# A change to a kernel

A Trainium2 kernel in Tile. Each change is traced through the code before it is run; then its result is given, and at the end why.

## The inputs

From the reference program:

~~~python
D_MODEL = 1024
BATCH = 1
SEQ = 1024
DEPTH = 1
FOX_HEADS = 8
FOX_DIM = 64
FOX_W = FOX_HEADS * FOX_DIM
DSA_HEADS = 8
DSA_DIM = 64
DSA_W = DSA_HEADS * DSA_DIM
IDX_HEADS = 8
IDX_DIM = 64
TOPK_MAX = 256
D_FF = 2816
QB = 128
ALPHA = (2.0 * DEPTH) ** 0.25
BETA = (8.0 * DEPTH) ** -0.25
LN_EPS = 1e-5
NEG_INF = -1e30
IDX_SCALE = (IDX_HEADS ** -0.5) * (IDX_DIM ** -0.5)
IN_WIDTHS = (FOX_W, FOX_W, FOX_W, FOX_HEADS,
             DSA_W, DSA_W, DSA_W, IDX_HEADS * IDX_DIM, IDX_DIM, IDX_HEADS,
             D_MODEL, D_MODEL)
IN_SCALES = (1.0, 1.0, BETA, 1.0,
             1.0, 1.0, BETA, 1.0, 1.0, 1.0,
             1.0, 1.0)
N_IN = sum(IN_WIDTHS)
kernel_name = "fox_dsa_gated_hybrid_deepnorm"
_drawn_inputs = setup_inputs
def setup_inputs(seed: int = 0) -> dict:
    key = jax.random.key(seed)
    keys = jax.random.split(key, 32)
    f32 = jnp.float32
    def nrm(k, shape, fan_in, scale=1.0):
        return jax.random.normal(k, shape, f32) * (scale * fan_in ** -0.5)
    x = jax.random.normal(keys[0], (BATCH, SEQ, D_MODEL), f32)
    in_keys = jax.random.split(keys[1], len(IN_WIDTHS))
    w_in = jnp.concatenate(
        [nrm(kk, (DEPTH, D_MODEL, w), D_MODEL, s)
         for kk, w, s in zip(in_keys, IN_WIDTHS, IN_SCALES)], axis=-1)
    b_forget = jax.random.uniform(keys[2], (DEPTH, FOX_HEADS), f32, 1.0, 6.0)
    w_branch_a = nrm(keys[3], (DEPTH, FOX_W, D_MODEL), FOX_W)
    w_branch_b = nrm(keys[4], (DEPTH, DSA_W, D_MODEL), DSA_W)
    w_out = nrm(keys[5], (DEPTH, D_MODEL, D_MODEL), D_MODEL, BETA)
    ln1_g = 1.0 + 0.02 * jax.random.normal(keys[6], (DEPTH, D_MODEL), f32)
    ln1_b = 0.02 * jax.random.normal(keys[7], (DEPTH, D_MODEL), f32)
    w_ffn_in = nrm(keys[8], (DEPTH, D_MODEL, 2 * D_FF), D_MODEL, BETA)
    w_ffn_out = nrm(keys[9], (DEPTH, D_FF, D_MODEL), D_FF, BETA)
    ln2_g = 1.0 + 0.02 * jax.random.normal(keys[10], (DEPTH, D_MODEL), f32)
    ln2_b = 0.02 * jax.random.normal(keys[11], (DEPTH, D_MODEL), f32)
    return {"x": x, "w_in": w_in, "b_forget": b_forget,
            "w_branch_a": w_branch_a, "w_branch_b": w_branch_b, "w_out": w_out,
            "ln1_g": ln1_g, "ln1_b": ln1_b,
            "w_ffn_in": w_ffn_in, "w_ffn_out": w_ffn_out,
            "ln2_g": ln2_g, "ln2_b": ln2_b}
def setup_inputs(seed=0):
    import zlib
    import numpy as np
    out = dict(_drawn_inputs(seed))
    spreads = {}
    factors = {'ln1_g': 2.732, 'ln1_b': 2.854, 'ln2_g': 2.926, 'ln2_b': 2.83}
    for name, (base, spread) in spreads.items():
        noise = np.random.default_rng([zlib.crc32(name.encode()), seed]).standard_normal(out[name].shape)
        drawn = base * np.exp(spread * noise) if base else spread * noise
        out[name] = __import__('jax').numpy.asarray(drawn.astype(out[name].dtype))
    for name, factor in factors.items():
        out[name] = (out[name] * factor).astype(out[name].dtype)
    return out
~~~

## The kernel

This version passes the check below.

~~~python
from contextlib import ExitStack
from itertools import chain
import concourse.bass as bass
import concourse.tile as tile
from concourse import mybir
from concourse._compat import with_exitstack
F32 = mybir.dt.float32
F32R = mybir.dt.float32r
BF = mybir.dt.bfloat16
I32 = mybir.dt.int32
AF = mybir.ActivationFunctionType
OP = mybir.AluOpType
AX = mybir.AxisListType
PS = bass.MemoryType.PSUM
DR = bass.MemoryType.DRAM
L = 1024
D = 1024
KT = 8
H = 8
NB = 8
FC = 22
ALPHA = 2.0 ** 0.25
LN_EPS = 1e-5
NEG = -1e30
SENT = -3e38
BIG = 2.0 ** 100
TOPK = 256
IDXT = 7
LAG = 2
W = (1, 1, 1, 1)
PW = 512
BIS = ((7, 6, 5),)
IDX_SCALE = (8 ** -0.5) * (64 ** -0.5)
NMM, NT = 2, 2
AHEAD, LASTC = 4, 6
NG = (1, 1, 2, 2, 2, 2, 2, 4)
ORDER = (3, 0, 2, 1)
PHB, PLB = 3, 3
A1 = (1, 2, 2, 2)
VD, LEAD, KSEL = 4, 5, 31
C_FQ, C_FK, C_FV, C_DQ, C_DK, C_DV, C_IQ, C_GA, C_GB, C_MISC = 0, 4, 8, 12, 16, 20, 24, 28, 36, 44
@with_exitstack
def trunk_kernel(ctx: ExitStack, tc: tile.TileContext, xT, xn, wt, wbr, wout, wfi, wfo,
                 lnp, bf, alq, alk, out):
    nc = tc.nc
    te, dve, act, pool, sp = nc.tensor, nc.vector, nc.scalar, nc.gpsimd, nc.sync
    def open_pool(name, bufs=1, **kw):
        s = ExitStack()
        p = s.enter_context(tc.tile_pool(name=name, bufs=bufs, reuse_waits="tile", **kw))
        return p, s
    cst, _c = open_pool("cst")
    ctx.enter_context(_c)
    dram, _d = open_pool("dram", space=DR)
    ctx.enter_context(_d)
    wp, _w = open_pool("wp")
    ctx.enter_context(_w)
    xm, _x = open_pool("xm")
    def f(ap):
        return ap.bitcast(F32)
    jp = wp.tile([128, 128], I32, name="jp", tag="wraw", bufs=2)
    pool.iota(jp, pattern=[[1, 128]], base=0, channel_multiplier=-1)
    identf = cst.tile([128, 128], F32, name="identf")
    dve.tensor_scalar(identf, jp, 0.0, None, op0=OP.is_equal)
    identb = cst.tile([128, 128], BF, name="identb")
    dve.tensor_copy(identb, identf)
    cmask = cst.tile([128, 128], BF, name="cmask")
    dve.tensor_scalar(cmask, jp, 0.0, NEG, op0=OP.is_gt, op1=OP.mult)
    sgn = cst.tile([128, 6, 8], F32, name="sgn")
    wab = cst.tile([128, 6, 8], F32, name="wab")
    epsb = cst.tile([128, 1], F32, name="epsb")
    dve.memset(epsb, LN_EPS)
    def load_w(src, hi=None, lo=None):
        raw = wp.tile([128, 1024], F32, name="wraw", tag="wraw", bufs=2)
        sp.dma_start(raw, src)
        if hi is None:
            hi = wp.tile([128, 1024], F32R, name="whi", tag="whi", bufs=2)
            lo = wp.tile([128, 1024], F32R, name="wlo", tag="wlo", bufs=2)
        act.activation(hi, raw, AF.Copy)
        pool.tensor_tensor(lo, raw, f(hi), op=OP.subtract)
        return hi, lo
    def mm3(ps, terms, first=True, last=True):
        n = len(terms)
        for i, (ah, al, bh, bl) in enumerate(terms):
            te.matmul(ps, ah, bh, start=(first and i == 0), stop=False)
            te.matmul(ps, al, bh, start=False, stop=False)
            te.matmul(ps, ah, bl, start=False, stop=(last and i == n - 1))
    XH = [xm.tile([128, KT, 512], F32R, name=f"xh{h}", tag="x", bufs=4) for h in range(2)]
    XL = [xm.tile([128, KT, 512], F32R, name=f"xl{h}", tag="x", bufs=4) for h in range(2)]
    def proj_half(ps, w, half, m=128, c0=0, n=512):
        hi, lo = w
        mm3(ps, [(hi[:, k * 128:k * 128 + m], lo[:, k * 128:k * 128 + m],
                  XH[half][:, k, c0:c0 + n], XL[half][:, k, c0:c0 + n]) for k in range(KT)])
    psA, _psA = open_pool("psA", space=PS)
    def ps_mm():
        return psA.tile([128, 512], F32, name="mm", tag="mm", bufs=NMM)
    def ps_s(nch):
        return psA.tile([128, nch, 512], F32, name="S", tag=f"S{nch}", bufs=1)
    odr = [dram.tile([4, 128, L], F32, name=f"odr{b}") for b in range(2)]
    gdr = [dram.tile([8, 128, L], F32, name=f"gdr{b}") for b in range(2)]
    mdr = dram.tile([8, 128, L], F32, name="mdr")
    fbd = dram.tile([H, 8, L], F32, name="fbd")
    ald = dram.tile([H, 2, L], F32, name="ald")
    alkd = dram.tile([2, L], F32, name="alkd")
    ydr = [dram.tile([128, D], F32, name=f"ydr{t}") for t in range(NB)]
    hdr = [dram.tile([2, 128, 512], F32, name=f"hdr{c}") for c in range(FC)]
    mk, _mk = open_pool("mk")
    SM = {i: mk.tile([128, 128 * (i + 1)], F32, name=f"sm{i}") for i in range(2, 8)}
    stk, _stk = open_pool("stk")
    idx, _idx = open_pool("idx")
    def load_raw(src):
        raw = wp.tile([128, 1024], F32, name="wraw", tag="wraw", bufs=2)
        sp.dma_start(raw, src)
        return raw
    def split_w(raw, eng):
        hi = wp.tile([128, 1024], F32R, name="whi", tag="whi", bufs=2)
        lo = wp.tile([128, 1024], F32R, name="wlo", tag="wlo", bufs=2)
        act.activation(hi, raw, AF.Copy)
        eng.tensor_tensor(lo, raw, f(hi), op=OP.subtract)
        return hi, lo
    rawm = load_raw(wt[C_MISC])
    for h in range(2):
        for k in range(KT):
            xr = idx.tile([128, 512], F32, name="xr", tag=("t4", "r")[k % 2], bufs=(4, 3)[k % 2])
            sp.dma_start(xr, xT[k][:, h * 512:h * 512 + 512])
            act.activation(XH[h][:, k, :], xr, AF.Copy)
            dve.tensor_tensor(XL[h][:, k, :], xr, f(XH[h][:, k, :]), op=OP.subtract)
            if h == 0 and k == 0:
                whm, wlm = split_w(rawm, dve)
        if h == 0:
            raw0 = load_raw(wt[C_IQ])
    ik1 = idx.tile([128, L], F32R, name="ik1")
    ik2 = idx.tile([128, L], F32R, name="ik2")
    iwT = idx.tile([8, L], F32, name="iwT", tag="t4", bufs=4)
    bft = cst.tile([128, 1], F32, name="bft")
    sp.dma_start(bft[32:40], bf)
    z = idx.tile([128, L], F32, name="z", tag="t4", bufs=4)
    for h in range(2):
        s = slice(h * 512, h * 512 + 512)
        ps = ps_mm()
        proj_half(ps, (whm, wlm), h)
        act.activation(ik1[64:128, s], ps[64:128], AF.Copy)
        dve.tensor_tensor(ik2[64:128, s], ps[64:128], f(ik1[64:128, s]), op=OP.subtract)
        act.activation(iwT[0:8, s], ps[0:8], AF.Copy, scale=IDX_SCALE)
        dve.tensor_scalar(z[32:40, s], ps[32:40], bft[32:40], None, op0=OP.add)
    sp.dma_start(f(ik1[0:64]), f(ik1[64:128]))
    sp.dma_start(f(ik2[0:64]), f(ik2[64:128]))
    pw = psA.tile([128, 6, 8], F32, name="pw", tag="T", bufs=NT)
    for b in range(6):
        te.transpose(pw[:, b, :], iwT[0:8, (b + 2) * 128:(b + 3) * 128], identf[0:8, 0:8])
    act.activation(wab, pw, AF.Abs)
    act.activation(sgn, pw, AF.Sign)
    R = slice(32, 40)
    def t4(name):
        return idx.tile([128, L], F32, name=name, tag="t4", bufs=4)
    e = t4("e")
    act.activation(e[R], z[R], AF.Abs)
    act.activation(e[R], e[R], AF.Exp, scale=-1.0)
    u = t4("u")
    dve.tensor_scalar(u[R], e[R], 1.0, None, op0=OP.add)
    ln = t4("ln")
    act.activation(ln[R], u[R], AF.Ln)
    dve.scalar_tensor_tensor(e[R], u[R], 1.0, e[R], op0=OP.subtract, op1=OP.subtract)
    act.activation(u[R], ln[R], AF.Exp, scale=-1.0)
    dve.tensor_tensor(e[R], e[R], u[R], op=OP.mult)
    dve.tensor_tensor(ln[R], ln[R], e[R], op=OP.subtract)
    dve.scalar_tensor_tensor(z[R], z[R], 0.0, ln[R], op0=OP.min, op1=OP.subtract)
    one = idx.tile([128, 128], F32, name="one")
    dve.memset(one, 1.0)
    cs = e
    for b in range(NB):
        s = slice(b * 128, b * 128 + 128)
        dve.tensor_tensor_scan(cs[R, s], one[R], z[R, s], 0.0, op0=OP.mult, op1=OP.add)
    tot = cst.tile([128, NB], F32, name="tot")
    off = cst.tile([128, NB], F32, name="off")
    dve.tensor_copy(tot[R], cs[R].rearrange("p (b t) -> p b t", b=NB)[:, :, 127])
    dve.tensor_tensor_scan(off[R], one[R, :NB], tot[R], 0.0, op0=OP.mult, op1=OP.add)
    dve.tensor_tensor(off[R], off[R], tot[R], op=OP.subtract)
    dve.tensor_tensor(cs[R].rearrange("p (b t) -> p b t", b=NB),
                      cs[R].rearrange("p (b t) -> p b t", b=NB),
                      off[R][:, :, None].to_broadcast([8, NB, 128]), op=OP.add)
    rr = [idx.tile([128, L], F32R, name=f"rr{i}", tag="t4", bufs=4) for i in range(2)]
    act.activation(rr[0][R], cs[R], AF.Copy)
    dve.tensor_tensor(rr[1][R], cs[R], f(rr[0][R]), op=OP.subtract)
    sp.dma_start(fbd[:, 0, :], f(rr[0][R]))
    sp.dma_start(fbd[:, 1, :], f(rr[1][R]))
    r2 = [idx.tile([128, L], F32R, name=f"r2{i}", tag="t4", bufs=4) for i in range(2)]
    for i in range(2):
        act.activation(r2[i][R], f(rr[i][R]), AF.Copy, scale=-1.0)
        sp.dma_start(fbd[:, 6 + i, :], f(r2[i][R]))
    on = idx.tile([128, L], F32R, name="on", tag="t4", bufs=4)
    act.activation(on[R], cs[R], AF.Copy, scale=0.0, bias=1.0)
    for r in (2, 3, 4, 5):
        sp.dma_start(fbd[:, r, :], f(on[R]))
    ar = idx.tile([128, L], F32, name="ar", tag="t4", bufs=4)
    sp.dma_start(ar[0:16], alq)
    sp.dma_start(ar[32:34], alk)
    arr = idx.tile([128, L], F32R, name="arr", tag="t4", bufs=4)
    act.activation(arr[0:16], ar[0:16], AF.Copy)
    act.activation(arr[32:34], ar[32:34], AF.Copy)
    sp.dma_start(ald.rearrange("h r t -> (h r) t"), f(arr[0:16]))
    sp.dma_start(alkd, f(arr[32:34]))
    for c in range(4):
        w = split_w(raw0, pool) if c == 0 else load_w(wt[C_IQ + c])
        iq = [idx.tile([128, 768], F32R, name="iq", tag="iq", bufs=4) for _ in range(2)]
        for q, (half, c0, n, d0) in enumerate(((0, 256, 256, 0), (1, 0, 512, 256))):
            ps = ps_mm()
            proj_half(ps[:, :n], w, half, c0=c0, n=n)
            for a in range(2):
                src = ps[a * 64:a * 64 + 64, :n]
                t = iq[a][:, d0:d0 + n]
                act.activation(t[0:64], src, AF.Copy)
                dve.tensor_tensor(t[64:128], src, f(t[0:64]), op=OP.subtract)
        for a in range(2):
            h = 2 * c + a
            for i in range(2, 8):
                n = 128 * (i + 1)
                nch = 1 if n <= 512 else 2
                m = n // nch
                if nch == 1 and i == 2:
                    S = [psA.tile([128, 512], F32, name="S", tag="O", bufs=1)]
                elif i == IDXT:
                    S = [psA.tile([128, 512], F32, name="S", tag="T", bufs=NT) for _ in range(2)]
                else:
                    S = [ps_s(nch)]
                lq = iq[a][:, (i - 2) * 128:(i - 1) * 128]
                r = idx.tile([128, L], F32, name="r", tag="r", bufs=3)
                rv = r[:, :n].rearrange("p (a b) -> p a b", a=nch)
                for x in range(nch):
                    o = S[x][:, :m] if len(S) == nch == 2 else (S[0][:, x, :m] if nch == 2 or i == 3 else S[0][:, :m])
                    te.matmul(o, lq, ik1[:, x * m:x * m + m], start=True, stop=False)
                    te.matmul(o, lq, ik2[:, x * m:x * m + m], start=False, stop=True)
                    if len(S) == nch:
                        act.activation(rv[:, x], o, AF.Relu, scale=wab[:, i - 2, h:h + 1])
                if len(S) < nch:
                    act.activation(rv, S[0][:, :, :m], AF.Relu, scale=wab[:, i - 2, h:h + 1])
                if h == 0:
                    dve.tensor_scalar(SM[i], r[:, :n], sgn[:, i - 2, h:h + 1], None, op0=OP.mult)
                else:
                    dve.scalar_tensor_tensor(SM[i], r[:, :n], sgn[:, i - 2, h:h + 1], SM[i],
                                             op0=OP.mult, op1=OP.add)
    for i in range(2, 8):
        dg = SM[i][:, i * 128:]
        pool.affine_select(dg, dg, pattern=[[-1, 128]], base=0, channel_multiplier=1,
                           compare_op=OP.is_ge, fill=NEG)
    _idx.close()
    def select_by_max(i):
        for _ in range(TOPK // 8):
            m8 = mk.tile([128, 8], F32, name="m8", tag="m8", bufs=2)
            dve.max(m8, SM[i])
            dve.match_replace(SM[i], m8, SM[i], SENT)
        dve.tensor_scalar(SM[i], SM[i], SENT, -BIG, op0=OP.not_equal, op1=OP.mult)
    def select_by_bisection(blocks, tag):
        nb = len(blocks)
        def st(n, dt=I32):
            return mk.tile([128, nb], dt, name=f"{n}{tag}")
        u, mp, nt, a, u1, v1, t = (st(n) for n in ("u", "mp", "nt", "a", "u1", "v1", "t"))
        s, thr, k = (st(n, F32) for n in ("s", "thr", "k"))
        for x, i in enumerate(blocks):
            dve.memset(thr[:, x:x + 1], float(2 * TOPK - 1 - 128 * (i + 1)))
        def count(bias):
            for x, i in enumerate(blocks):
                j = at.tile([128, L], BF, name="junk", tag="junk", bufs=1)
                act.activation(j[:, :128 * (i + 1)], SM[i], AF.Sign, bias=bias(x), accum_out=s[:, x:x + 1])
            dve.tensor_tensor(a, s, thr, op=OP.is_ge)
        count(lambda x: 0.0)
        dve.tensor_scalar(u, a, 31, None, op0=OP.logical_shift_left)
        dve.tensor_scalar(mp, a, 1, None, op0=OP.subtract)
        dve.tensor_scalar(mp, mp, 0x7FFFFFFF, None, op0=OP.bitwise_and)
        for b in range(30, -1, -1):
            dve.scalar_tensor_tensor(nt, u, 1 << b, mp, op0=OP.bitwise_or, op1=OP.bitwise_xor)
            count(lambda x: f(nt)[:, x:x + 1])
            dve.scalar_tensor_tensor(u, a, b, u, op0=OP.logical_shift_left, op1=OP.bitwise_or)
        dve.tensor_scalar(u1, u, 0xFFFF, None, op0=OP.bitwise_and)
        dve.tensor_scalar(u1, u1, 1, None, op0=OP.add)
        dve.tensor_scalar(t, u, 16, None, op0=OP.logical_shift_right)
        dve.tensor_scalar(v1, u1, 16, None, op0=OP.logical_shift_right)
        dve.tensor_tensor(t, t, v1, op=OP.add)
        dve.tensor_scalar(u1, u1, 0xFFFF, None, op0=OP.bitwise_and)
        dve.scalar_tensor_tensor(u1, t, 16, u1, op0=OP.logical_shift_left, op1=OP.bitwise_or)
        dve.tensor_scalar(mp, mp, -0x80000000, None, op0=OP.bitwise_xor)
        dve.tensor_tensor(v1, u1, mp, op=OP.bitwise_xor)
        for x, i in enumerate(blocks):
            j = at.tile([128, L], BF, name="junk", tag="junk", bufs=1)
            dve.tensor_scalar(j[:, :128 * (i + 1)], SM[i], f(v1)[:, x:x + 1], 0.0, op0=OP.is_ge, op1=OP.add,
                              accum_out=s[:, x:x + 1])
        dve.tensor_scalar(a, s, float(TOPK), None, op0=OP.is_ge)
        dve.tensor_scalar(a, a, 31, 31, op0=OP.logical_shift_left, op1=OP.arith_shift_right)
        dve.tensor_tensor(v1, u, u1, op=OP.bitwise_xor)
        dve.tensor_tensor(v1, v1, a, op=OP.bitwise_and)
        dve.tensor_tensor(v1, v1, u, op=OP.bitwise_xor)
        dve.tensor_tensor(v1, v1, mp, op=OP.bitwise_xor)
        dve.tensor_scalar(t, v1, 0x7FFFFFFF, None, op0=OP.bitwise_and)
        dve.tensor_scalar(k, f(t), 2.0 ** -126, None, op0=OP.is_ge)
        dve.tensor_tensor(k, k, f(v1), op=OP.mult)
        for x, i in enumerate(blocks):
            S, ki, ci = SM[i], k[:, x:x + 1], s[:, x:x + 1]
            j = at.tile([128, L], BF, name="junk", tag="junk", bufs=1)
            dve.tensor_scalar(j[:, :128 * (i + 1)], S, ki, 0.0, op0=OP.is_gt, op1=OP.add, accum_out=ci)
            dve.tensor_scalar(ci, ci, -1.0, float(TOPK), op0=OP.mult, op1=OP.add)
            for c in range(0, 128 * (i + 1), 512):
                m = min(512, 128 * (i + 1) - c)
                Sc = S[:, c:c + m]
                e = at.tile([128, 512], BF, name="e", tag="e")[:, :m]
                cum = at.tile([128, 512], F32, name="cum", tag="cum")[:, :m]
                dve.tensor_scalar(e, Sc, ki, None, op0=OP.is_equal)
                dve.tensor_tensor_scan(cum, e, e, 0.0, op0=OP.add, op1=OP.max)
                dve.scalar_tensor_tensor(e, cum, ci, e, op0=OP.is_le, op1=OP.mult)
                if c + m < 128 * (i + 1):
                    dve.tensor_tensor(ci, ci, cum[:, m - 1:m], op=OP.subtract)
                dve.scalar_tensor_tensor(Sc, Sc, ki, e, op0=OP.is_gt, op1=OP.add)
                dve.tensor_scalar(Sc, Sc, BIG, BIG, op0=OP.mult, op1=OP.subtract)
    at, _at = open_pool("at")
    def proj_steps(ps, w, half):
        hi, lo = w
        for k in range(KT):
            mm3(ps, [(hi[:, k * 128:k * 128 + 128], lo[:, k * 128:k * 128 + 128],
                      XH[half][:, k], XL[half][:, k])], k == 0, k == KT - 1)
            yield
    def gate(br, c):
        w = load_w(wt[(C_GA, C_GB)[br] + c])
        for h in range(2):
            ps = ps_mm()
            yield from proj_steps(ps, w, h)
            g = at.tile([128, 512], F32, name="g", tag="g", bufs=2)
            act.activation(g, ps, AF.Tanh, scale=0.5)
            sp.dma_start(gdr[br][c, :, h * 512:h * 512 + 512], g)
    def project(br, pr, made):
        qc, kc, vc = ((C_FQ, C_FK, C_FV), (C_DQ, C_DK, C_DV))[br]
        T = [[stk.tile([128, L], F32R, name=nm, tag=nm, bufs=3) for nm in ("Q1", "K1", "Q2", "K2")]
             for _ in range(2)]
        w = load_w(wt[qc + pr])
        for h in range(2):
            s = slice(h * 512, h * 512 + 512)
            ps = ps_mm()
            yield from proj_steps(ps, w, h)
            for a in range(2):
                Q1 = T[a][0]
                src = ps[a * 64:a * 64 + 64]
                act.activation(Q1[0:64, s], src, AF.Copy, scale=0.125)
                dve.scalar_tensor_tensor(Q1[64:128, s], src, 0.125, f(Q1[0:64, s]),
                                         op0=OP.mult, op1=OP.subtract)
        w = load_w(wt[kc + pr])
        for h in range(2):
            s = slice(h * 512, h * 512 + 512)
            ps = ps_mm()
            yield from proj_steps(ps, w, h)
            for a in range(2):
                K1, K2 = T[a][1], T[a][3]
                src = ps[a * 64:a * 64 + 64]
                act.activation(K1[0:64, s], src, AF.Copy)
                dve.tensor_tensor(K2[0:64, s], src, f(K1[0:64, s]), op=OP.subtract)
        for a in range(2):
            hd = 2 * pr + a
            Q1, K1, Q2, K2 = T[a]
            sp.dma_start(f(Q2[0:64]), f(Q1[0:64]))
            sp.dma_start(f(K1[64:128]), f(K1[0:64]))
            if br == 0:
                sp.dma_start(f(Q2[64:68]), fbd[hd, 0:4])
                sp.dma_start(f(K2[64:68]), fbd[hd, 4:8])
            else:
                sp.dma_start(f(Q2[64:66]), ald[hd])
                sp.dma_start(f(K2[64:66]), alkd)
        V = [at.tile([128, NB, 128], F32R, name="V", tag="V", bufs=3) for _ in range(2)]
        made += [t + [v] for t, v in zip(T, V)]
        w = load_w(wt[vc + pr])
        vT = []
        def turn_v(h):
            tv = ps_mm().rearrange("p (t c) -> p t c", t=4)
            for t in range(4):
                te.transpose(tv[:, t, :], vT[h][:, t * 128:t * 128 + 128], identf)
            for a in range(2):
                src = tv[:, :, a * 64:a * 64 + 64]
                hv = V[a][:, h * 4:h * 4 + 4, 0:64]
                act.activation(hv, src, AF.Copy)
                dve.tensor_tensor(V[a][:, h * 4:h * 4 + 4, 64:128], src, f(hv), op=OP.subtract)
        for h in range(2):
            ps = ps_mm()
            for k, _ in enumerate(proj_steps(ps, w, h)):
                if h and k == VD:
                    turn_v(0)
                yield
            vT.append(at.tile([128, 512], F32, name="vT", tag="g", bufs=2))
            act.activation(vT[h], ps, AF.Copy)
        late.append(lambda: turn_v(1))
    def weigh(br, G, P, Q1, K1, Q2, K2):
        nb = 4 if br == 0 else 2
        if True:
            for i in (2 * G, 2 * G + 1):
                n = 128 * (i + 1)
                nn = max(n, 256)
                nch = 1 if n <= 512 else 2
                m = nn // nch
                S = ps_s(nch)
                qs = slice(i * 128, i * 128 + 128)
                diag = br == 0 or i < 2
                d0 = i * 128 - (nch - 1) * m
                for x in range(nch):
                    ks = slice(x * m, x * m + m)
                    te.matmul(S[:, x, :m], Q1[:, qs], K1[:, ks], start=True, stop=False)
                    if diag and x == nch - 1:
                        te.matmul(S[:, x, d0:d0 + 128], identb, cmask, start=False, stop=False)
                    te.matmul(S[:, x, :m], Q2[:64 + nb, qs], K2[:64 + nb, ks], start=False, stop=True)
                m = n // nch
                Sv = S[:, :nch, :m]
                p = at.tile([128, L], F32, name="p", tag="p", bufs=4)[:, :n]
                pv = p.rearrange("p (a b) -> p a b", a=nch)
                st = at.tile([128, 4], F32, name="st", tag="st", bufs=6)
                if diag:
                    dve.tensor_reduce(st[:, 1:2], Sv, axis=AX.XY, op=OP.max, negate=True)
                    act.activation(pv, Sv, AF.Exp, bias=st[:, 1:2], accum_out=st[:, 2:3])
                else:
                    dve.tensor_tensor_reduce(pv, Sv, SM[i].rearrange("p (a b) -> p a b", a=nch), 1.0, SENT,
                                             op0=OP.add, op1=OP.max, accum_out=st[:, 0:1])
                    dve.tensor_scalar(st[:, 1:2], st[:, 0:1], -1.0, None, op0=OP.mult)
                    act.activation(p, p, AF.Exp, bias=st[:, 1:2], accum_out=st[:, 2:3])
                dve.reciprocal(st[:, 3:4], st[:, 2:3])
                for c in range(0, n, PW):
                    pc = p[:, c:min(n, c + PW)]
                    pool.tensor_scalar(pc, pc, st[:, 3:4], 1.0, op0=OP.mult, op1=OP.mult)
                P.append(p)
                yield
    def average(br, hd, G, P, V):
        if True:
            O = psA.tile([128, 256], F32, name="O", tag="O", bufs=1)
            def turn(y):
                T = psA.tile([128, 512], F32, name="T", tag="T", bufs=NT)
                ph = at.tile([128, 512], F32R, name="ph", tag="ph", bufs=PHB)
                pl = at.tile([128, 512], F32R, name="pl", tag="pl", bufs=PLB)
                last = y == G
                blocks = [(1, 0, 0), (2, 0, 1), (3, 1, 1)] if last else \
                    [(0, 0, 0), (1, 0, 1), (2, 1, 0), (3, 1, 1)]
                if last:
                    blocks = [(2, 0, 0), (3, 0, 1), (1, 1, 1)]
                    c = 128
                    pool.memset(f(ph[:, 0:128]), 0.0)
                    pool.memset(f(pl[:, 0:128]), 0.0)
                else:
                    c = 0
                for s, jj, qq in blocks:
                    j = 2 * y + jj
                    te.transpose(T[:, s * 128:s * 128 + 128], P[qq][:, j * 128:j * 128 + 128], identf)
                act.activation(ph[:, c:], T[:, c:], AF.Copy)
                dve.tensor_tensor(pl[:, c:], T[:, c:], f(ph[:, c:]), op=OP.subtract)
                return last, ph, pl
            def gather(y, last, ph, pl):
                for jj in range(2):
                    j = 2 * y + jj
                    r0 = ((1 - jj) if last else jj) * 256
                    te.matmul(O, V[:, j, :], ph[:, r0:r0 + 256], start=(j == 0), stop=False)
                    te.matmul(O, V[:, j, :], pl[:, r0:r0 + 256], start=False, stop=(last and jj == 1))
            ready = []
            for y in range(G + 1):
                ready.append(turn(y))
                yield
                if len(ready) > LAG:
                    gather(y - LAG, *ready.pop(0))
                    if y < G or ready:
                        yield
            while ready:
                gather(G + 1 - len(ready), *ready.pop(0))
                if ready:
                    yield
            o = at.tile([64, 256], F32, name="o", tag="o", bufs=3)
            act.activation(o, O[64:128], AF.Copy)
            dve.tensor_tensor(o, O[0:64], o, op=OP.add)
            r0 = (hd % 2) * 64
            sp.dma_start(odr[br][hd // 2, r0:r0 + 64, G * 256:G * 256 + 256], o)
            yield
    def branch(br, oh, ol, emit):
        for k in range(4):
            raw = bp.tile([128, L], F32, name="oraw", tag="oraw", bufs=2)
            sp.dma_start(raw, odr[br][k])
            act.activation(oh[k], raw, AF.Copy)
            dve.tensor_tensor(ol[k], raw, f(oh[k]), op=OP.subtract)
        for c in range(8):
            if c % 2 == 0:
                wh, wl = load_w(wbr[br, c // 2])
            b0 = (c % 2) * 512
            for h in range(2):
                s = slice(h * 512, h * 512 + 512)
                g = bp.tile([128, 512], F32, name="g", tag="g", bufs=4)
                sp.dma_start(g, gdr[br][c, :, s])
                ps = ps_b()
                mm3(ps, [(wh[:, b0 + k * 128:b0 + k * 128 + 128], wl[:, b0 + k * 128:b0 + k * 128 + 128],
                          oh[k][:, s], ol[k][:, s]) for k in range(4)])
                dve.scalar_tensor_tensor(g, g, 1.0, ps, op0=OP.add, op1=OP.mult)
                emit(c, h, g)
            if c % 2:
                k = br * 4 + c // 2
                load_w(wout[k * 128:k * 128 + 128], WOH[k], WOL[k])
    gates = [gate(br, c) for br in range(2) for c in range(8)]
    units = [[] for _ in range(8)]
    late = []
    def filler():
        count = 0
        for n in range(8):
            for g in [gates.pop(0) for _ in range(NG[n])] + \
                    ([project(*divmod(n + 1, 4), units[n + 1])] if n < 7 else []):
                for _ in g:
                    count += 1
                    if late and count >= VD:
                        late.pop()()
                    yield
                count = 0
        while late:
            late.pop()()
    total = [16 * g + (48 if n < 7 else 0) for n, g in enumerate(NG)]
    done = [0]
    def fill(work, upto):
        while done[0] < upto:
            done[0] += 1
            next(work, None)
    def scores(k, P):
        n, a, G = todo[k]
        return weigh(n // 4, G, P, *units[n][a][:4])
    todo = [(n, a, G) for n in range(8) for a in range(2) for G in ORDER]
    order = tc.manual_schedule(engines={te.engine})
    order.__enter__()
    for _ in project(0, 0, units[0]):
        pass
    work = filler()
    P = []
    for _ in scores(0, P):
        fill(work, done[0] + LEAD)
    lead = done[0]
    for k, (n, a, G) in enumerate(todo):
        Pn = []
        ahead = scores(k + 1, Pn) if k < 63 else iter(())
        back = average(n // 4, 2 * (n % 4) + a, G, P, units[n][a][4])
        nb = 2 * (G + 1)
        slots = [back] * nb
        slots.insert(A1[G], ahead)
        slots.insert(0, ahead)
        if k == KSEL:
            for blocks in BIS:
                select_by_bisection(blocks, blocks[0])
            for i in range(2, 8):
                if not any(i in blocks for blocks in BIS):
                    select_by_max(i)
        at0 = done[0]
        part = sum(W[g] for _, _, g in todo[8 * n:k + 1])
        goal = sum(total[:n]) + total[n] * part // (2 * sum(W)) + lead * (64 - k) // 64
        for x, g in enumerate(slots):
            next(g, None)
            fill(work, at0 + (goal - at0) * (x + 1) // len(slots))
        for g in (ahead, back):
            for _ in g:
                pass
        P = Pn
    for _ in work:
        pass
    order.__exit__(None, None, None)
    _at.close()
    _psA.close()
    psB, _psB = open_pool("psB", space=PS)
    def ps_b():
        return psB.tile([128, 512], F32, name="ob", tag="ob", bufs=6)
    _stk.close()
    _mk.close()
    bp, _bp = open_pool("bp")
    wo, _wo = open_pool("wo", side="right")
    WOH, WOL = [], []
    for k in range(KT):
        WOH.append(wo.tile([128, D], F32R, name=f"woh{k}"))
        WOL.append(wo.tile([128, D], F32R, name=f"wol{k}"))
    OA = [xm.tile([128, 4, L], F32R, name=f"oa{x}", tag="x", bufs=4) for x in range(2)]
    MH, ML = [], []
    for h in range(2):
        MH.append(xm.tile([128, KT, 512], F32R, name=f"mh{h}", tag="x", bufs=4))
        ML.append(xm.tile([128, KT, 512], F32R, name=f"ml{h}", tag="x", bufs=4))
    OB = [[bp.tile([128, L], F32R, name=f"ob{x}{k}") for k in range(4)] for x in range(2)]
    def emit_b(c, h, g):
        m = bp.tile([128, 512], F32, name="m", tag="m", bufs=2)
        sp.dma_start(m, mdr[c, :, h * 512:h * 512 + 512])
        dve.tensor_tensor(g, g, m, op=OP.add)
        act.activation(MH[h][:, c], g, AF.Copy, scale=0.5)
        dve.scalar_tensor_tensor(ML[h][:, c], g, 0.5, f(MH[h][:, c]), op0=OP.mult, op1=OP.subtract)
    branch(0, [OA[0][:, k] for k in range(4)], [OA[1][:, k] for k in range(4)],
           lambda c, h, g: sp.dma_start(mdr[c, :, h * 512:h * 512 + 512], g))
    branch(1, OB[0], OB[1], emit_b)
    _bp.close()
    order = tc.manual_schedule(engines={te.engine})
    order.__enter__()
    fin, _fin = open_pool("fin")
    Y = [fin.tile([128, D], F32, name=f"y{t}") for t in range(NB)]
    for t in range(NB):
        sp.dma_start(Y[t], xn[t * 128:t * 128 + 128])
    def ln_vec(pool_, i):
        v = pool_.tile([128, D], F32, name=f"ln{i}")
        sp.dma_start(v, lnp[i:i + 1].to_broadcast([128, D]))
        return v
    def add_half(y, ns, ps, bs, n):
        dve.scalar_tensor_tensor(y[:, ns], y[:, ns], ALPHA, ps, op0=OP.mult, op1=OP.add)
        dve.bn_stats(bs[:, n, :], y[:, ns])
    def layer_norm(pool_, y, bs, g, b, spread=False):
        mv = pool_.tile([128, 6], F32, name="mv", tag="mv", bufs=2)
        dve.bn_aggr(mv[:, 0:2], bs)
        act.activation(mv[:, 2:3], mv[:, 1:2], AF.Sqrt, bias=epsb)
        dve.reciprocal(mv[:, 3:4], mv[:, 2:3])
        dve.tensor_scalar(mv[:, 4:5], mv[:, 1:2], LN_EPS, mv[:, 3:4], op0=OP.add, op1=OP.mult)
        dve.scalar_tensor_tensor(mv[:, 5:6], mv[:, 4:5], -0.5, mv[:, 3:4], op0=OP.mult, op1=OP.mult)
        dve.scalar_tensor_tensor(mv[:, 4:5], mv[:, 5:6], 1.5, mv[:, 3:4], op0=OP.add, op1=OP.mult)
        for n in range(2):
            ns = slice(n * 512, n * 512 + 512)
            dve.scalar_tensor_tensor(y[:, ns], y[:, ns], mv[:, 0:1], g[:, ns], op0=OP.subtract, op1=OP.mult)
            if spread:
                act.activation(y[:, ns], y[:, ns], AF.Copy, scale=mv[:, 4:5])
                pool.tensor_tensor(y[:, ns], y[:, ns], b[:, ns], op=OP.add)
            else:
                dve.scalar_tensor_tensor(y[:, ns], y[:, ns], mv[:, 4:5], b[:, ns], op0=OP.mult, op1=OP.add)
            yield ns
    def turn_x1(t):
        out = []
        for q in range(2):
            tp = psB.tile([128, 4, 128], F32, name="tp", tag="tp", bufs=2)
            for k in range(4):
                te.transpose(tp[:, k, :], Y[t][:, (q * 4 + k) * 128:(q * 4 + k) * 128 + 128], identf)
            out.append(tp)
        return out
    x0h = xm.tile([128, KT, 512], F32R, name="x0h", tag="x", bufs=4)
    x0l = xm.tile([128, KT, 512], F32R, name="x0l", tag="x", bufs=4)
    x1h = xm.tile([128, KT, 512], F32R, name="x1h", tag="x", bufs=4)
    x1l = xm.tile([128, KT, 512], F32R, name="x1l", tag="x", bufs=4)
    B11, B21 = ((x0h[:, q * 4:q * 4 + 4], x0l[:, q * 4:q * 4 + 4]) for q in range(2))
    B22, T1 = ((x1h[:, q * 4:q * 4 + 4], x1l[:, q * 4:q * 4 + 4]) for q in range(2))
    def first_half(t):
        s = slice(t * 128, t * 128 + 128)
        for tp, (h, l) in zip(turn_x1(t), (B11, B21)):
            act.activation(h[:, :, s], tp, AF.Copy)
            dve.tensor_tensor(l[:, :, s], tp, f(h[:, :, s]), op=OP.subtract)
    g1, b1 = ln_vec(fin, 0), ln_vec(fin, 1)
    for t in range(NB):
        half, c0 = divmod(t * 128, 512)
        bs = fin.tile([128, 2, 6], F32, name="bs", tag="bs", bufs=2)
        for n in range(2):
            ns = slice(n * 512, n * 512 + 512)
            ps = ps_b()
            mm3(ps, [(MH[half][:, k, c0:c0 + 128], ML[half][:, k, c0:c0 + 128],
                      WOH[k][:, ns], WOL[k][:, ns]) for k in range(KT)])
            add_half(Y[t], ns, ps, bs, n)
        for _ in layer_norm(fin, Y[t], bs, g1, b1):
            pass
        sp.dma_start(ydr[t], Y[t])
        if t >= 4:
            first_half(t - 4)
    _wo.close()
    ffr, _ffr = open_pool("ffr", side="right")
    T2, T3, T4 = ([ffr.tile([128, 4, 512], F32R, name=f"{n}{x}") for x in "hl"] for n in ("t2", "t3", "t4"))
    def second_half(t):
        s = slice(t * 128, t * 128 + 128)
        (b11h, b11l), (b21h, b21l), (b22h, b22l), (t1h, t1l), (t2h, t2l), (t3h, t3l), (t4h, t4l) = \
            ((h[:, :, s], l[:, :, s]) for h, l in (B11, B21, B22, T1, T2, T3, T4))
        b12, b22 = turn_x1(4 + t)
        ra, rb = (fin.tile([128, 2, 4, 128], F32, name=n, tag=n) for n in (f"y{t % 2 * 2}", f"y{t % 2 * 2 + 1}"))
        r1, r2, r3, r4 = ra[:, 0], ra[:, 1], rb[:, 0], rb[:, 1]
        dve.tensor_tensor(r1, b12, f(b11h), op=OP.subtract)
        act.activation(b22h, b22, AF.Copy)
        dve.tensor_tensor(r1, r1, f(b11l), op=OP.subtract)
        dve.tensor_tensor(r2, b22, r1, op=OP.subtract)
        dve.tensor_tensor(b22l, b22, f(b22h), op=OP.subtract)
        dve.tensor_tensor(r3, r2, f(b11h), op=OP.subtract)
        pool.tensor_tensor(r4, f(b21h), r2, op=OP.subtract)
        act.activation(t1h, r1, AF.Copy)
        act.activation(t2h, r2, AF.Copy)
        dve.tensor_tensor(r3, r3, f(b11l), op=OP.subtract)
        pool.tensor_tensor(r4, r4, f(b21l), op=OP.add)
        dve.tensor_tensor(t1l, r1, f(t1h), op=OP.subtract)
        act.activation(t3h, r3, AF.Copy)
        dve.tensor_tensor(t2l, r2, f(t2h), op=OP.subtract)
        act.activation(t4h, r4, AF.Copy)
        pool.tensor_tensor(t3l, r3, f(t3h), op=OP.subtract)
        pool.tensor_tensor(t4l, r4, f(t4h), op=OP.subtract)
    ring = [(wp, "whi", 2), (wp, "wlo", 2), (wp, "whi", 2), (wp, "wlo", 2)] + [(ffr, "ws", 3)] * 3
    def slot():
        at_ = ring.pop(0)
        ring.append(at_)
        return at_[0].tile([128, 2, 512], F32R, name="w", tag=at_[1], bufs=at_[2])
    def split(s, raw):
        act.activation(s[:, 0], raw, AF.Copy)
        pool.tensor_tensor(s[:, 1], raw, f(s[:, 0]), op=OP.subtract)
    def product(ps, w, x, first=True, last=True):
        mm3(ps, [(w[:, 0, k * 128:k * 128 + 128], w[:, 1, k * 128:k * 128 + 128], x[0][:, k], x[1][:, k])
                 for k in range(4)], first, last)
    def c11(bank, w, between=None):
        ps = bank()
        product(ps, w[0], B11)
        u = ffr.tile([128, 2, 512], F32, name="u", tag="u", bufs=AHEAD)
        act.activation(u[:, 0], ps, AF.Copy)
        if between:
            between()
        ps = bank()
        product(ps, w[1], B21)
        dve.tensor_tensor(u[:, 1], ps, u[:, 0], op=OP.add)
        act.activation(u[:, 1], u[:, 1], AF.Silu)
        return u
    ahead = []
    turns = [lambda t=t: second_half(t) for t in range(4)]
    turns.pop(0)()
    for c in range(AHEAD):
        raw = load_raw(wfi[c])
        w = [slot(), slot()]
        split(w[0], raw[:, 0:512])
        split(w[1], raw[:, 512:1024])
        ahead.append(c11(ps_b, w, turns.pop(0) if c % 2 == 0 else None))
        if c % 2 and turns:
            turns.pop(0)()
    for turn in turns:
        turn()
    _fin.close()
    _psB.close()
    psC, _psC = open_pool("psC", space=PS)
    def ps_c():
        return psC.tile([128, 512], F32, name="pb", tag="pb", bufs=8)
    ffl, _ffl = open_pool("ffl")
    ring[0:0] = [(ffl, "wt", 4)] * 4
    for c in range(FC):
        g = load_raw(wfi[c])
        up = ffl.tile([128, 1024], F32, name="wup", tag="wup", bufs=2)
        sp.dma_start(up, wfi[FC + c])
        g1_, g2_, u1_, u2_ = g[:, 0:512], g[:, 512:1024], up[:, 0:512], up[:, 512:1024]
        new = c >= len(ahead)
        a11, a12 = (slot(), slot()) if new else (None, None)
        s2, s3, s1, s4, a22 = (slot() for _ in range(5))
        r1, r2, r3, r4 = (ffl.tile([128, 512], F32, name="ss", tag="ss", bufs=4) for _ in range(4))
        dve.tensor_tensor(r1, u1_, u2_, op=OP.add)
        dve.tensor_tensor(r2, r1, g1_, op=OP.subtract)
        dve.tensor_tensor(r3, g1_, u1_, op=OP.subtract)
        dve.tensor_tensor(r4, g2_, r2, op=OP.subtract)
        if new:
            split(a11, g1_)
            split(a12, g2_)
        split(s2, r2)
        split(s3, r3)
        split(s1, r1)
        split(s4, r4)
        split(a22, u2_)
        u = c11(ps_c, (a11, a12)) if new else ahead[c]
        h = ffl.tile([128, 2, 512], F32, name="h", tag="h", bufs=2)
        U, sg, h0, h1 = u[:, 0], u[:, 1], h[:, 0], h[:, 1]
        def add(to, w, x, *more):
            ps = ps_c()
            product(ps, w, x)
            for o, i in ((to, to), *more) if to is not None else more:
                dve.tensor_tensor(o, ps, i, op=OP.add)
        add(U, s2, T2)
        add(None, s3, T3, (h0, U))
        add(None, s1, T1, (h1, h0), (U, U))
        add(U, s4, B22)
        act.activation(U, U, AF.Silu)
        add(h0, a22, T4)
        dve.tensor_tensor(h1, h1, U, op=OP.mult)
        dve.tensor_tensor(h0, h0, sg, op=OP.mult)
        sp.dma_start(hdr[c].rearrange("a p t -> p a t"), h)
    _ffl.close()
    _x.close()
    _ffr.close()
    _psC.close()
    fo, _fo = open_pool("fo")
    fe, _fe = open_pool("fe")
    fy, _fy = open_pool("fy", side="right")
    fring = [(fe, 3)] * 3 + [(fo, 5)] * 5
    psD, _psD = open_pool("psD", space=PS)
    V2 = []
    def down(half):
        acc = [[psD.tile([128, 512], F32, name="acc", tag="acc", bufs=8) for _ in range(2)] for _ in range(4)]
        tiles = []
        for c in range(FC):
            home, bufs = fring.pop(0)
            fring.append((home, bufs))
            oh, ol = (home.tile([128, D], F32R, name=n, tag=n, bufs=bufs) for n in ("foh", "fol"))
            load_w(wfo[c * 128:c * 128 + 128], oh, ol)
            hr = fe.tile([128, 512], F32, name="hr", tag="hr", bufs=3)
            sp.dma_start(hr, hdr[c][half])
            hh, hl = (home.tile([128, 512], F32R, name=n, tag=n, bufs=bufs) for n in ("hh", "hl"))
            act.activation(hh, hr, AF.Copy)
            dve.tensor_tensor(hl, hr, f(hh), op=OP.subtract)
            tiles.append((hh, hl, oh, ol))
            if c < FC - LASTC:
                for t in range(4):
                    step(acc, t, tiles[c:], c)
        if not V2:
            V2.extend((ln_vec(fy, 2), ln_vec(fy, 3)))
        for t in range(4):
            y = fy.tile([128, D], F32, name="y", tag="y", bufs=3)
            tt = half * 4 + t
            sp.dma_start(y, ydr[tt])
            bs = fy.tile([128, 2, 6], F32, name="bs", tag="bs", bufs=2)
            for n in range(2):
                step(acc, t, tiles[FC - LASTC:], FC - LASTC, (n,))
                add_half(y, slice(n * 512, n * 512 + 512), acc[t][n], bs, n)
            for ns in layer_norm(fy, y, bs, *V2, tt < 6):
                sp.dma_start(out[tt * 128:tt * 128 + 128, ns], y[:, ns])
    def step(acc, t, tiles, c, halves=(0, 1)):
        s = slice(t * 128, t * 128 + 128)
        for n in halves:
            ns = slice(n * 512, n * 512 + 512)
            mm3(acc[t][n], [(hh[:, s], hl[:, s], oh[:, ns], ol[:, ns]) for hh, hl, oh, ol in tiles],
                c == 0, c + len(tiles) == FC)
    down(0)
    down(1)
    order.__exit__(None, None, None)
    _psD.close()
    _fe.close()
    _fo.close()
    _fy.close()
def _layout(i):
    import numpy as np
    def chunks(w):
        k, n = w.shape
        return w.reshape(k // 128, 128, n // 128, 128).transpose(2, 1, 0, 3)
    x = np.asarray(i["x"])[0]
    w = np.asarray(i["w_in"])[0]
    misc = np.zeros((1024, 128), w.dtype)
    misc[:, 0:8] = w[:, 3656:3664]
    misc[:, 32:40] = w[:, 1536:1544]
    misc[:, 64:128] = w[:, 3592:3656]
    tr = np.concatenate([w[:, 0:1536], w[:, 1544:3080], w[:, 3080:3592], w[:, 3664:5712], misc], axis=1)
    wt = chunks(tr).reshape(-1, 128, 1024)
    wbr = np.stack([chunks(np.asarray(i[n])[0]) for n in ("w_branch_a", "w_branch_b")])
    wbr = wbr.reshape(2, 4, 2, 128, 512).transpose(0, 1, 3, 2, 4).reshape(2, 4, 128, 1024)
    wfi = chunks(np.asarray(i["w_ffn_in"])[0]).reshape(-1, 128, 1024)
    lnp = np.stack([np.asarray(i[n])[0] for n in ("ln1_g", "ln1_b", "ln2_g", "ln2_b")])
    t = np.arange(1024, dtype=np.float32)
    alq = np.zeros((16, 1024), np.float32)
    for h in range(8):
        alq[2 * h] = -(2.0 ** -(h + 1)) * t
        alq[2 * h + 1] = 2.0 ** -(h + 1)
    alk = np.stack([np.ones(1024, np.float32), t])
    return {"xT": x.T, "xn": x, "wt": wt, "wbr": wbr, "wout": np.asarray(i["w_out"])[0],
            "wfi": wfi, "wfo": np.asarray(i["w_ffn_out"])[0], "lnp": lnp,
            "bf": np.asarray(i["b_forget"]).reshape(8, 1), "alq": alq, "alk": alk}
def kernel(**inputs):
    import numpy as _np
    import concourse.bacc as _bacc
    import concourse.tile as _tile
    from concourse import mybir as _mybir
    from concourse.bass_utils import run_bass_kernel_spmd as _run
    nc = _bacc.Bacc("TRN2", target_bir_lowering=False, num_devices=1)
    arrays, args = {}, {}
    for name, a in _layout(inputs).items():
        a = _np.ascontiguousarray(a)
        arrays[f"in_{name}_dram"] = a
        args[name] = nc.dram_tensor(f"in_{name}_dram", a.shape, _mybir.dt.from_np(a.dtype),
                                    kind="ExternalInput").ap()
    args["xT"] = args["xT"].rearrange("(k p) t -> k p t", p=128)
    o = nc.dram_tensor("out_0_dram", (1024, 1024), _mybir.dt.float32, kind="ExternalOutput").ap()
    with _tile.TileContext(nc) as tc:
        trunk_kernel(tc, **args, out=o)
    r = _run(nc, [arrays], core_ids=[0])
    return r.results[0]["out_0_dram"].reshape(1, 1024, 1024)
~~~

## The check

Each version is built for the chip and then run in the instruction-level simulator with its race detector on. The run must end, and the outputs must be finite and agree with the reference within bounds. A version can fail by a data race, a semaphore race, a deadlock, NaN or inf, wrong values, a read of memory that it has not written, or a refusal by the build. The simulator fills memory that was never written with NaN and refuses most reads of bytes that still belong to an earlier tile. Tile gives a tile its slot at its first write; tiles of one tag take their slots in the order in which the code first writes them, while other ready work may be reordered; a deadlock over slots is found when the kernel is built.

## Change 1, to the kernel above

~~~diff
--- before.py
+++ after.py
@@ -32,7 +32,7 @@
 BIS = ((7, 6, 5),)
 IDX_SCALE = (8 ** -0.5) * (64 ** -0.5)
 NMM, NT = 2, 2
-AHEAD, LASTC = 4, 6
+AHEAD, LASTC = 2, 6
 NG = (1, 1, 2, 2, 2, 2, 2, 4)
 ORDER = (3, 0, 2, 1)
 PHB, PLB = 3, 3
@@ -554,7 +554,7 @@
     _psA.close()
     psB, _psB = open_pool("psB", space=PS)
     def ps_b():
-        return psB.tile([128, 512], F32, name="ob", tag="ob", bufs=6)
+        return psB.tile([128, 512], F32, name="ob", tag="ob", bufs=4)
     _stk.close()
     _mk.close()
     bp, _bp = open_pool("bp")
@@ -609,14 +609,12 @@
             else:
                 dve.scalar_tensor_tensor(y[:, ns], y[:, ns], mv[:, 4:5], b[:, ns], op0=OP.mult, op1=OP.add)
             yield ns
-    def turn_x1(t):
-        out = []
-        for q in range(2):
-            tp = psB.tile([128, 4, 128], F32, name="tp", tag="tp", bufs=2)
-            for k in range(4):
-                te.transpose(tp[:, k, :], Y[t][:, (q * 4 + k) * 128:(q * 4 + k) * 128 + 128], identf)
-            out.append(tp)
-        return out
+    def turn(src, h, l):
+        tp = psB.tile([128, 4, 128], F32, name="tp", tag="tp", bufs=4)
+        for k in range(4):
+            te.transpose(tp[:, k, :], src[:, k * 128:k * 128 + 128], identf)
+        act.activation(h, tp, AF.Copy)
+        dve.tensor_tensor(l, tp, f(h), op=OP.subtract)
     x0h = xm.tile([128, KT, 512], F32R, name="x0h", tag="x", bufs=4)
     x0l = xm.tile([128, KT, 512], F32R, name="x0l", tag="x", bufs=4)
     x1h = xm.tile([128, KT, 512], F32R, name="x1h", tag="x", bufs=4)
@@ -625,10 +623,20 @@
     B22, T1 = ((x1h[:, q * 4:q * 4 + 4], x1l[:, q * 4:q * 4 + 4]) for q in range(2))
     def first_half(t):
         s = slice(t * 128, t * 128 + 128)
-        for tp, (h, l) in zip(turn_x1(t), (B11, B21)):
-            act.activation(h[:, :, s], tp, AF.Copy)
-            dve.tensor_tensor(l[:, :, s], tp, f(h[:, :, s]), op=OP.subtract)
+        for q, (h, l) in enumerate((B11, B21)):
+            turn(Y[t][:, q * 512:q * 512 + 512], h[:, :, s], l[:, :, s])
+    def sums(t, eng):
+        a, b = slice(0, 512), slice(512, 1024)
+        y, z = Y[t], Y[t + 4]
+        r = fin.tile([128, 512], F32, name="r2", tag="r2", bufs=4)
+        eng.tensor_tensor(y[:, a], z[:, a], y[:, a], op=OP.subtract)
+        eng.tensor_tensor(r, z[:, b], y[:, a], op=OP.subtract)
+        eng.tensor_tensor(z[:, a], z[:, b], z[:, a], op=OP.subtract)
+        eng.tensor_tensor(y[:, b], y[:, b], r, op=OP.subtract)
+        return [(r, T2), (z[:, a], T3), (y[:, a], T1), (z[:, b], B22), (y[:, b], T4)]
     g1, b1 = ln_vec(fin, 0), ln_vec(fin, 1)
+    T2, T3, T4 = [], [], []
+    made = []
     for t in range(NB):
         half, c0 = divmod(t * 128, 512)
         bs = fin.tile([128, 2, 6], F32, name="bs", tag="bs", bufs=2)
@@ -643,34 +651,17 @@
         sp.dma_start(ydr[t], Y[t])
         if t >= 4:
             first_half(t - 4)
+            made.append(sums(t - 4, pool if t < 7 else dve))
     _wo.close()
     ffr, _ffr = open_pool("ffr", side="right")
-    T2, T3, T4 = ([ffr.tile([128, 4, 512], F32R, name=f"{n}{x}") for x in "hl"] for n in ("t2", "t3", "t4"))
-    def second_half(t):
-        s = slice(t * 128, t * 128 + 128)
-        (b11h, b11l), (b21h, b21l), (b22h, b22l), (t1h, t1l), (t2h, t2l), (t3h, t3l), (t4h, t4l) = \
-            ((h[:, :, s], l[:, :, s]) for h, l in (B11, B21, B22, T1, T2, T3, T4))
-        b12, b22 = turn_x1(4 + t)
-        ra, rb = (fin.tile([128, 2, 4, 128], F32, name=n, tag=n) for n in (f"y{t % 2 * 2}", f"y{t % 2 * 2 + 1}"))
-        r1, r2, r3, r4 = ra[:, 0], ra[:, 1], rb[:, 0], rb[:, 1]
-        dve.tensor_tensor(r1, b12, f(b11h), op=OP.subtract)
-        act.activation(b22h, b22, AF.Copy)
-        dve.tensor_tensor(r1, r1, f(b11l), op=OP.subtract)
-        dve.tensor_tensor(r2, b22, r1, op=OP.subtract)
-        dve.tensor_tensor(b22l, b22, f(b22h), op=OP.subtract)
-        dve.tensor_tensor(r3, r2, f(b11h), op=OP.subtract)
-        pool.tensor_tensor(r4, f(b21h), r2, op=OP.subtract)
-        act.activation(t1h, r1, AF.Copy)
-        act.activation(t2h, r2, AF.Copy)
-        dve.tensor_tensor(r3, r3, f(b11l), op=OP.subtract)
-        pool.tensor_tensor(r4, r4, f(b21l), op=OP.add)
-        dve.tensor_tensor(t1l, r1, f(t1h), op=OP.subtract)
-        act.activation(t3h, r3, AF.Copy)
-        dve.tensor_tensor(t2l, r2, f(t2h), op=OP.subtract)
-        act.activation(t4h, r4, AF.Copy)
-        pool.tensor_tensor(t3l, r3, f(t3h), op=OP.subtract)
-        pool.tensor_tensor(t4l, r4, f(t4h), op=OP.subtract)
-    ring = [(wp, "whi", 2), (wp, "wlo", 2), (wp, "whi", 2), (wp, "wlo", 2)] + [(ffr, "ws", 3)] * 3
+    for T, n in ((T2, "t2"), (T3, "t3"), (T4, "t4")):
+        T += [ffr.tile([128, 4, 512], F32R, name=f"{n}{x}") for x in "hl"]
+    turns = [(src, [v[:, :, t * 128:t * 128 + 128] for v in T]) for t, m in enumerate(made) for src, T in m]
+    def some_turns(n):
+        for src, (h, l) in turns[:n]:
+            turn(src, h, l)
+        del turns[:n]
+    ring = [(wp, "whi", 2), (wp, "wlo", 2), (wp, "whi", 2), (wp, "wlo", 2)] + [(ffr, "ws", 2)] * 2
     def slot():
         at_ = ring.pop(0)
         ring.append(at_)
@@ -694,18 +685,14 @@
         act.activation(u[:, 1], u[:, 1], AF.Silu)
         return u
     ahead = []
-    turns = [lambda t=t: second_half(t) for t in range(4)]
-    turns.pop(0)()
+    some_turns(4)
     for c in range(AHEAD):
         raw = load_raw(wfi[c])
         w = [slot(), slot()]
         split(w[0], raw[:, 0:512])
         split(w[1], raw[:, 512:1024])
-        ahead.append(c11(ps_b, w, turns.pop(0) if c % 2 == 0 else None))
-        if c % 2 and turns:
-            turns.pop(0)()
-    for turn in turns:
-        turn()
+        ahead.append(c11(ps_b, w, lambda: some_turns(4)))
+        some_turns(4 if c < AHEAD - 1 else 0)
     _fin.close()
     _psB.close()
     psC, _psC = open_pool("psC", space=PS)
@@ -750,7 +737,7 @@
         add(h0, a22, T4)
         dve.tensor_tensor(h1, h1, U, op=OP.mult)
         dve.tensor_tensor(h0, h0, sg, op=OP.mult)
-        sp.dma_start(hdr[c].rearrange("a p t -> p a t"), h)
+        (sp if c < FC - 2 else act).dma_start(hdr[c].rearrange("a p t -> p a t"), h)
     _ffl.close()
     _x.close()
     _ffr.close()
@@ -758,20 +745,20 @@
     fo, _fo = open_pool("fo")
     fe, _fe = open_pool("fe")
     fy, _fy = open_pool("fy", side="right")
-    fring = [(fe, 3)] * 3 + [(fo, 5)] * 5
+    fring = [(fe, n) for n in range(3)] + [(fo, n) for n in range(3, 8)]
     psD, _psD = open_pool("psD", space=PS)
     V2 = []
     def down(half):
         acc = [[psD.tile([128, 512], F32, name="acc", tag="acc", bufs=8) for _ in range(2)] for _ in range(4)]
         tiles = []
         for c in range(FC):
-            home, bufs = fring.pop(0)
-            fring.append((home, bufs))
-            oh, ol = (home.tile([128, D], F32R, name=n, tag=n, bufs=bufs) for n in ("foh", "fol"))
+            home, n = fring.pop(0)
+            fring.append((home, n))
+            oh, ol = (home.tile([128, D], F32R, name=f"{v}{n}") for v in ("foh", "fol"))
+            hh, hl = (home.tile([128, 512], F32R, name=f"{v}{n}") for v in ("hh", "hl"))
             load_w(wfo[c * 128:c * 128 + 128], oh, ol)
             hr = fe.tile([128, 512], F32, name="hr", tag="hr", bufs=3)
             sp.dma_start(hr, hdr[c][half])
-            hh, hl = (home.tile([128, 512], F32R, name=n, tag=n, bufs=bufs) for n in ("hh", "hl"))
             act.activation(hh, hr, AF.Copy)
             dve.tensor_tensor(hl, hr, f(hh), op=OP.subtract)
             tiles.append((hh, hl, oh, ol))
~~~

### Trace

1. The diff, in order.
- `AHEAD` goes 4 to 2: trips of the early gate loop, and `bufs` of tag `u` in `ffr`.
- `ps_b`: tag `ob` 6 to 4 banks. New `turn` uses tag `tp` with 4 banks (was 2).
- `first_half` calls `turn` on `Y[t]` and writes `B11`, `B21`.
- New `sums` works in place on `Y[t]`, `Y[t + 4]` and a tile of tag `r2` (4 bufs of 2 KiB, pool `fin`), on gpsimd or vector.
- `T2, T3, T4` start as empty lists and are extended from `ffr`. `second_half` goes. `turns` becomes a flat list consumed by `some_turns(n)`.
- `ring`: tag `ws` 3 to 2, with two entries.
- The early loop calls `some_turns` in place of `turns.pop(0)()`.
- The last two `hdr` stores are issued from `act`.
- `fring` carries slot numbers; `foh`, `fol`, `hh`, `hl` become eight single-buffer tags each.

2. PSUM. `ob` 4 plus `tp` 4 is 8 banks of 2 KiB, the whole buffer. `tp` is [128, 4, 128] fp32, which is 2048 bytes, one bank. The four transposes overwrite disjoint columns and nothing accumulates there; the Trainium skill's PSUM page calls four transposes packed into one bank fine for that reason. The `ob` chains sit in other banks. Closed.

3. SBUF while `fin` and `wo` are open, in bytes:
- `cst` about 1536; `wp` 6 x 4096 = 24576; `xm` 4 x 16384 = 65536.
- `fin`: `y0..y7` 32768, two `ln` rows 8192, `r2` 4 x 2048 = 8192, `bs` and `mv` about 192, together 49344.
- `wo` 16 x 4096 = 65536.

The sum is 206528. The Trainium skill's SBUF page leaves about 208 KiB, 212992. After `_wo.close()`, `ffr` takes 6 x 8192 + 2 x 4096 + 2 x 4096 = 65536, the same total. It fits.

4. Is the algebra of `sums` the old one? With y = `Y[t]`, z = `Y[t + 4]`: y[a] = b11, y[b] = b21, z[a] = b12, z[b] = b22.
- `eng.tensor_tensor(y[:, a], z[:, a], y[:, a], op=OP.subtract)` gives b12 - b11, the old r1, to `T1`.
- `r` = b22 - r1, the old r2, to `T2`.
- z[a] = b22 - b12. The old r3 = r2 - b11 = b22 - b12 + b11 - b11, equal, to `T3`.
- y[b] = b21 - r2, the old r4, to `T4`. z[b] is untouched and goes to `B22`.

All five match.

5. Does an in-place write overtake a reader? `sp.dma_start(ydr[t], Y[t])` and `first_half(t - 4)` read `Y[t]` and `Y[t-4]` and are traced before `sums`, so the tracked write-after-read edges hold. `first_half(0)` to `first_half(3)` each precede the `sums` that destroys b11. `sums` runs four times and `r2` has four buffers, so no `r` is recycled. Operands are fp32 in SBUF, both starting at partition 0; gpsimd is never given a PSUM operand. Closed.

6. Are the lists bound correctly? `made` stores the objects `T2`, `T3`, `T4` while empty; `T += [...]` extends the same lists in place; `turns` is built afterwards, so `[v[...] for v in T]` yields two views each. `T1` and `B22` are pairs already. `del turns[:n]` mutates without rebinding. Closed.

7. Is every entry of `turns` consumed? `made` receives one item for each of t = 4, 5, 6, 7, and each holds five pairs: 20 entries. Indices 0-4 are block 0, 5-9 block 1, 10-14 block 2, 15-19 block 3. The calls are:
- before the loop, `some_turns(4)`: 4 done;
- c = 0, inside `c11` through `between()`: 8 done;
- c = 0, `some_turns(4 if c < AHEAD - 1 else 0)` with 0 < 1: 12 done;
- c = 1, `between()`: 16 done;
- c = 1, the same line with 1 < 1 false: `some_turns(0)`, still 16.

Then `_fin.close()` follows. The old `for turn in turns: turn()` that drained the rest is removed and no other call exists. Is `between()` perhaps called more than once? `c11` holds it in a single `if between:`. Four entries stay.

8. Which bytes are they? Index 15 is `(r, T2)` for block 3, done. Indices 16 to 19 are `(z[:, a], T3)`, `(y[:, a], T1)`, `(z[:, b], B22)`, `(y[:, b], T4)` with slice 384:512. So columns 384 to 511 of both halves of `T3`, `T1`, `B22` and `T4` have no writer. Could another line fill them? `x1h` and `x1l` are written only through `B22` and `T1`, and `t3`, `t4` only through `turn`. None does.

9. Who reads them? In the main FFN loop, c = 0, the first `add(U, s2, T2)` is whole. Then `add(None, s3, T3, (h0, U))` calls `product`, whose moving operand is `x[0][:, k]`, all 512 columns of `T3`, k = 0 to 3. Columns 384:512 are read with no write behind them. `ffr` was opened on the right directly after `_wo.close()`, in the space of the `woh`/`wol` tiles, so the bytes last belonged to those tiles. The same follows for `T1`, `B22` in the `x` slots (earlier `MH`/`ML` or the like) and `T4`. This does not depend on timing.

10. Remaining hunks.
- `ring`: the early loop takes four `wp` slots. Afterwards it has 4 + 4 + 2 = 10 entries, and one c holds at most 7. `u` with 2 bufs: c = 2 waits for c = 0, whose readers are earlier in program order. No cycle.
- `act.dma_start` is a legal HWDGE issue with fp32 to fp32; the later `hr` load is a tracked read of `hdr`.
- `fring`: 8 slots, each single-buffered, reused at distance 8; the last 6 tiles held by `LASTC` leave two free. `n` in the f-strings is read when the generators are unpacked on the spot, and the later `for n in range(2)` comes after. Closed.

11. Weighing. Algebra, space, banks and slots hold. The one fault is the count in step 7: 16 of 20 turns emitted, so the second product of the first FFN chunk reads columns of `T3` never written under that tile. It is certain on every schedule and met before any output exists. The simulator should refuse that read as bytes of an earlier tile or never written; NaN spreading to the output would be the lesser alternative.

Verdict before the run: it reads memory that it has not written, or goes out of bounds (chance of passing: 3 in 100).

### Result

The version read memory that it had not written, or went out of bounds.

~~~text
RuntimeError: Attempt to read data for sbuf tensor t3h_9796 (id: 1390) accessed memory that's potentially conflicting with
  - woh2_8402 (line 564, id: 1240)
~~~

## Trying a fix

Steps 7 to 9 found this: `t3h_9796` (id 1390) is the high half of `T3`, and `woh2_8402` (line 564, id 1240) is the `wo` tile under its unwritten columns. The repair is to emit the last four of 20 turns, here before `_fin.close()`.

~~~diff
--- before.py
+++ after.py
@@ -693,5 +693,5 @@
         split(w[1], raw[:, 512:1024])
         ahead.append(c11(ps_b, w, lambda: some_turns(4)))
-        some_turns(4 if c < AHEAD - 1 else 0)
+        some_turns(4)
     _fin.close()
     _psB.close()
~~~

The calls now take 4 + 2 x (4 + 4) = 20 entries, so columns 384 to 511 of `T3`, `T1`, `B22` and `T4` get their writers while `fin` and `psB` are open. No tile is added to SBUF, and `tp` keeps four banks with readers earlier in the code. The main risk is a second fault further on, in the reworked `fring` or `hdr` stores. The failing version had already been built, which weighs against a slot deadlock or overflow there. Chance of passing: 92 in 100.

The patched version passed the check.

The pass confirms that 20 turns cover what the matmuls read, in the simulator; the patched version was not run on a chip. The patch cures the fault: it emits the four missing turns rather than quieting the check, and adds no wait beyond theirs. No part of the change is given up. A `some_turns(len(turns))` just before `_fin.close()` would serve too. The `fring`, `ring` and `hdr` hunks passed only together with the rest.

## Why change 1 failed

The deciding rule comes from the check as printed and from the code: each column that a matmul reads must have been written under the tile that now holds it. Before the change, `second_half` ran once for each of the four blocks, and its call for block 3 wrote these columns. On a chip, not run, the matmuls would multiply whatever bytes are left there and give wrong FFN values for tokens 384 to 511 and 896 to 1023.

The trace in hindsight. Steps 7 to 9 decided it and hold: the count, the unwritten columns, then the first reader and the earlier owner. Recounted, the space totals, the eight PSUM banks and the ten ring entries against at most seven held also stand. Step 7's words that the old loop "drained the rest" are loose, since with `AHEAD` 4 the four calls were already popped before it. The pass of the patched version, with the same algebra, in-place `sums`, ring and `fring`, settles the doubts of steps 2 to 6 and 10 for the simulator only. No step rests on left-out lines.

To carry over. When per-block work is flattened into one list that fixed-size calls consume, add up the calls over every trip, the last included, against the length of the list, then find who reads what the leftovers should have written.
